# A change to a kernel

A Trainium2 kernel in raw Bass. Each change is traced through the code before it is run; then its result is given, and at the end why.

## The inputs

From the reference program:

~~~python
D_MODEL = 1024
BATCH = 1
SEQ = 256
DEPTH = 2
N_A_LAYERS = DEPTH // 2
N_B_LAYERS = DEPTH - N_A_LAYERS
A_HEADS = 4
A_QK_DIM = D_MODEL // 2 // A_HEADS
A_V_DIM = D_MODEL // A_HEADS
A_CHUNK = 64
GATE_SOFTCAP = 15.0
A_IN_DIM = 2 * A_HEADS * A_QK_DIM + 2 * A_HEADS * A_V_DIM + 2 * A_HEADS
B_GROUPS = ((128, 1), (512, 4), (2048, 16))
N_GROUPS = len(B_GROUPS)
B_HEAD_DIM = 64
B_HEADS = D_MODEL // B_HEAD_DIM
B_BLOCK = 128
REL_BUCKETS = 32
REL_MAX_DIST = 2048
D_FF = 2816
CONV_WIDTH = 3
EPS = 1e-6
kernel_name = "yoco_mlstm_dilated_attn_convffn"
_drawn_inputs = setup_inputs
def setup_inputs(seed: int = 0) -> dict:
    key = jax.random.key(seed)
    ks = jax.random.split(key, 20)
    f32 = jnp.float32
    nrm = lambda k, s, sc: jax.random.normal(k, s, f32) * sc
    att_w = N_GROUPS * B_HEADS * B_HEAD_DIM
    return {
        "x": nrm(ks[0], (BATCH, SEQ, D_MODEL), 1.0),
        "a_norm_g": 1.0 + nrm(ks[1], (N_A_LAYERS, D_MODEL), 0.02),
        "a_w_in": nrm(ks[2], (N_A_LAYERS, D_MODEL, A_IN_DIM), D_MODEL ** -0.5),
        "a_b_if": jnp.concatenate([nrm(ks[3], (N_A_LAYERS, A_HEADS), 0.1),
                                   3.0 + 3.0 * jax.random.uniform(ks[4], (N_A_LAYERS, A_HEADS), f32)], axis=-1),
        "a_hnorm_g": 1.0 + nrm(ks[5], (N_A_LAYERS, A_HEADS, A_V_DIM), 0.02),
        "a_w_out": nrm(ks[6], (N_A_LAYERS, A_HEADS * A_V_DIM, D_MODEL), (A_HEADS * A_V_DIM) ** -0.5),
        "kv_norm_g": 1.0 + nrm(ks[7], (D_MODEL,), 0.02),
        "w_kv": nrm(ks[8], (D_MODEL, 2 * att_w), D_MODEL ** -0.5),
        "b_norm_g": 1.0 + nrm(ks[9], (N_B_LAYERS, D_MODEL), 0.02),
        "b_w_q": nrm(ks[10], (N_B_LAYERS, D_MODEL, att_w), D_MODEL ** -0.5),
        "b_w_out": nrm(ks[11], (N_B_LAYERS, B_HEADS * B_HEAD_DIM, D_MODEL), (B_HEADS * B_HEAD_DIM) ** -0.5),
        "rel_bias": nrm(ks[12], (REL_BUCKETS, N_GROUPS * B_HEADS), 0.5),
        "f_norm_g": 1.0 + nrm(ks[13], (DEPTH, D_MODEL), 0.02),
        "f_w_up": nrm(ks[14], (DEPTH, D_MODEL, 2 * D_FF), D_MODEL ** -0.5),
        "f_conv_w": nrm(ks[15], (DEPTH, CONV_WIDTH, 2 * D_FF), CONV_WIDTH ** -0.5),
        "f_conv_b": nrm(ks[16], (DEPTH, 2 * D_FF), 0.01),
        "f_w_down": nrm(ks[17], (DEPTH, D_FF, D_MODEL), D_FF ** -0.5),
        "final_norm_g": 1.0 + nrm(ks[18], (D_MODEL,), 0.02),
    }
def setup_inputs(seed=0):
    import zlib
    import numpy as np
    out = dict(_drawn_inputs(seed))
    spreads = {}
    factors = {'a_hnorm_g': 4.619,
     'kv_norm_g': 8.0,
     'b_norm_g': 8.0,
     'f_norm_g': 2.861,
     'f_conv_b': 5.929,
     'final_norm_g': 2.901}
    for name, (base, spread) in spreads.items():
        noise = np.random.default_rng([zlib.crc32(name.encode()), seed]).standard_normal(out[name].shape)
        drawn = base * np.exp(spread * noise) if base else spread * noise
        out[name] = __import__('jax').numpy.asarray(drawn.astype(out[name].dtype))
    for name, factor in factors.items():
        out[name] = (out[name] * factor).astype(out[name].dtype)
    return out
~~~

## The kernel

This version passes the check below. Parts that the changes do not touch are left out, as marked.

~~~python
from contextlib import ExitStack
import concourse.bass as bass
import numpy as np
from concourse import mybir
P = 128
D = 1024
S = 256
KD = D // P
NT = S // P
CW = 256
SLOT = KD * CW
RING = 3
AH, DK, DV = 4, 128, 256
FF = 2816
KF = FF // P
PAIRS = FF // CW
NG, BH, DH = 3, 16, 64
HB = CW // DH
NHB = BH // HB
EPS = 1e-6
CAP = 15.0
BUCKETS, MAXD = 32, 2048
GROUPS = ((128, 1), (512, 4), (2048, 16))
DIST = 384
MASKED = -1e30
DOWN_K = ((0, 8), (8, 16), (16, 22))
U_IN, U_AOUT = 0, 12
U_UP0, U_DOWN0 = 16, 38
U_QKV, U_BOUT = 50, 86
U_UP1, U_DOWN1 = 90, 112
U_END = 124
T_IN, T_AOUT = 0, 12
T_UP0, T_DOWN0 = 16, 38
T_QKV, T_BOUT = 42, 78
T_UP1, T_DOWN1 = 82, 104
E_UP0, E_QKV, E_UP1, E_END = 24, 68, 140, 184
FB = (2, 3, 0, 1)
V_A, V_KV, V_B, V_F0, V_F1, V_FIN, V_HN = range(0, 56, 8)
V_CONV = 56
V_END = V_CONV + 2 * 4 * 2 * KF
BODY = (("q", 1), ("k", 1), ("q", 2), ("k", 2), ("v", 0), ("v", 1), ("v", 2), ("q", 0), ("k", 0))
U_BODY = 52
F32 = mybir.dt.float32
F32R = mybir.dt.float32r
ALU = mybir.AluOpType
ACT = mybir.ActivationFunctionType
def distance_tables():
    dist = 255 - np.arange(DIST)
    exact = BUCKETS // 2
    d = np.maximum(dist, 0)
    ratio = np.log(np.maximum(d, 1) / exact) / np.log(MAXD / exact)
    large = np.minimum(exact + (ratio * (BUCKETS - exact)).astype(np.int64), BUCKETS - 1)
    bucket = np.where(d < exact, d, large)
    onehot = (bucket[None, :] == np.arange(BUCKETS)[:, None]).astype(np.float32)
    mask = np.stack([np.where((dist >= 0) & (dist % dil == 0) & (dist <= win), 0.0, MASKED)
                     for win, dil in GROUPS]).astype(np.float32)
    group = np.repeat(np.eye(NG, dtype=np.float32), BH, axis=1)
    return onehot, mask, group
def build(nc, xT, vectors, b_if, a_w_in, a_w_out, w_kv, b_w_q, b_w_out, rel_bias, f_w_up,
          f_w_down, onehot, mask, group, out):
    ctx = ExitStack()
    with ctx:
        sems = {}
        def sem(name):
            sems[name] = ctx.enter_context(nc.semaphore(name))
            return sems[name]
        at = [(int(nc.sbuf_base) + 63) // 64 * 64]
        def place(name, shape, dt=F32, arena=None):
            cur = at if arena is None else arena
            n = 4
            for s in shape[1:]:
                n *= s
            t = nc.alloc_sbuf_tensor_at(name, shape, dt, offset=cur[0])
            cur[0] += (n + 63) // 64 * 64
            return t
        raw = [place(f"raw{s}", [P, SLOT]) for s in range(RING)]
        whi = [place(f"whi{s}", [P, KD, CW], F32R) for s in range(RING)]
        wlo = [place(f"wlo{s}", [P, KD, CW], F32R) for s in range(RING)]
        X = place("X", [P, KD, S])
        xsA = place("xsA", [P, KD, 2, S], F32R)
# ... lines 81 to 95 left out
        wg = place("wg", [P, KD, 2 * AH], F32, ar)
        wgh = place("wgh", [P, KD, 2 * AH], F32R, ar)
# ... lines 98 to 120 left out
        EE = place("EE", [P, AH, 384], F32, ar)
        SD = place("SD", [P, AH, 384], F32, ar)
        EB = place("EB", [P, AH, S], F32, ar)
# ... lines 124 to 135 left out
        QT = place("QT", [P, NG, 2, S], F32, ar)
        KT = place("KT", [P, NG, 2, S], F32, ar)
# ... lines 138 to 142 left out
        SB = place("SB", [P, 2, NG * S], F32, ar)
# ... lines 144 to 151 left out
        Y = place("Y", [P, KD, S], F32, ar)
        assert at[0] <= nc.sbuf_usable_end
        bank = [ctx.enter_context(nc.psum_tensor(f"bank{b}", [P, 512], F32)) for b in range(3)]
        two = [ctx.enter_context(nc.psum_tensor(f"banks{b}", [P, 1024], F32)) for b in (34, 56)]
        bank += [two[0][:, 0:512], two[0][:, 512:1024], two[1][:, 0:512], two[1][:, 512:1024]]
        bank.append(ctx.enter_context(nc.psum_tensor("bank7", [P, 512], F32)))
        bvd = nc.dram_tensor("bias_by_distance", (NG * BH, DIST), F32, kind="Internal")
        raw_in = [sem(f"raw_in{s}") for s in range(RING)]
        hi_done = [sem(f"hi_done{s}") for s in range(RING)]
        lo_done = [sem(f"lo_done{s}") for s in range(RING)]
        w_used = [sem(f"w_used{s}") for s in range(RING)]
        x_in = [sem("x_in0"), sem("x_in1")]
        v_in, c_in, g_in = sem("v_in"), sem("c_in"), sem("g_in")
        bv_out, bi_in, y_out = sem("bv_out"), [sem(f"bi_in{h}") for h in range(HB)], sem("y_out")
        consts = sem("consts")
        bt_done, bt_copied = sem("bt_done"), sem("bt_copied")
        tile_done = sem("tile_done")
        ev_done = sem("ev_done")
        x_new = sem("x_new")
        sq_done = sem("sq_done")
        acc_zero = sem("acc_zero")
        acc_done = sem("acc_done")
        xhi_done = sem("xhi_done")
        xlo_done = sem("xlo_done")
        warm = sem("warm")
        ss_done = sem("ss_done")
        root_done, rstd_done = sem("root_done"), sem("rstd_done")
        wgh_done, wgl_done, gtm_done = sem("wgh_done"), sem("wgl_done"), sem("gtm_done")
        gtt_done = sem("gtt_done")
        gates_ps, gseq, gact = sem("gates_ps"), sem("gseq"), sem("gact")
# ... lines 182 to 202 left out
        block = ctx.enter_context(nc.Block())
        def rnd(n, i=0, step=0):
            return n // RING + i * (step // RING) if step else n // RING
        def ge(eng, s, v):
            if not (isinstance(v, int) and v <= 0):
                eng.wait_ge(s, v)
        def col(c):
            return vcols[:, c:c + 1]
        def head_out(hb, h, part):
            rows = slice((h % 2) * DH, (h % 2 + 1) * DH)
            dst = aTs[rows, bass.ds(hb * 2 + h // 2, 1), part, :]\
                .rearrange("p a (b t) -> p (a b) t", b=NT)
            src = bank[(7, 4)[h // 2]][rows, (h % 2) * S:(h % 2 + 1) * S]\
                .rearrange("p (b t) -> p b t", b=NT)[:, :, ::-1]
            return dst, src
        def n_v(n):
            last, j = divmod(n - U_BODY, 27)
            return last * 18 + 2 * (j - 4)
        def conv_col(layer, tap, ch):
            return vcols[:, bass.ds(ch + (V_CONV + (4 * layer + tap) * 2 * KF), 1)]
        @block.sync
        def _(sp):
            def load(n, i, step, src, nk):
                s = n % RING
                if n >= RING:
                    sp.wait_ge(lo_done[s], rnd(n, i, step))
                sp.dma_start(raw[s][:, 0:nk * CW].rearrange("p (k c) -> p k c", c=CW),
                             src).then_inc(raw_in[s], 16)
            def cols(w, c):
                return w.rearrange("(k p) n -> p k n", p=P)[:, :, bass.ds(c, CW)]
            w_in = a_w_in[0]
            for u in range(12):
                load(U_IN + u, 0, 0, cols(w_in, u * CW), KD)
                if u == 0:
                    for half in range(2):
                        ks = slice(4 * half, 4 * half + 4)
                        sp.dma_start(X[:, ks, :], xT[:, ks, :]).then_inc(x_in[half], 16)
            for u in range(4):
                load(U_AOUT + u, 0, 0, cols(a_w_out[0], u * CW), KD)
            def ffn(layer, u_up, u_down):
                w = f_w_up[layer]
                def pair(n, i, step, p):
                    load(n, i, step, cols(w, p * CW), KD)
                    load(n + 1, i, step, cols(w, p * CW + FF), KD)
                pair(u_up, 0, 0, 0)
                with sp.Fori(0, 3) as i:
                    for j in range(3):
                        pair(u_up + 2 + 2 * j, i, 6, i * 3 + (1 + j))
                pair(u_up + 20, 0, 0, PAIRS - 1)
                wd = f_w_down[layer].rearrange("(k p) n -> p k n", p=P)
                with sp.Fori(0, 4) as i:
                    for j, (k0, k1) in enumerate(DOWN_K):
                        load(u_down + j, i, 3, wd[:, k0:k1, bass.ds(i * CW, CW)], k1 - k0)
            ffn(0, U_UP0, U_DOWN0)
            def block_unit(n, i, step, hb, kind, g):
                w = b_w_q[0] if kind == "q" else w_kv
                load(n, i, step, cols(w, hb * CW + (g + NG * (kind == "v")) * D), KD)
            block_unit(U_QKV, 0, 0, 0, "q", 0)
            block_unit(U_QKV + 1, 0, 0, 0, "k", 0)
# ... lines 262 to 269 left out
            for q in range(4):
                sp.wait_ge(yn_done, 2 * q + 2)
                sp.dma_start(out[:, 2 * q:2 * q + 2, :], Y[:, 2 * q:2 * q + 2, :])\
                    .then_inc(y_out, 16)
            sp.wait_ge(y_out, 16 * 4)
            sp.wait_ge(bv_out, 16)
        @block.gpsimd
        def _(pool):
            g = nc.gpsimd
            g.memset(ident[:], 0.0).then_inc(consts, 1)
            g.memset(sel[:], 0.0).then_inc(consts, 1)
            g.memset(ones[:], 1.0).then_inc(consts, 1)
            g.memset(epsc[:], EPS).then_inc(consts, 1)
            g.memset(onec[:], 1.0).then_inc(consts, 1)
            g.memset(gones[:], 1.0).then_inc(consts, 1)
            pool.wait_ge(consts, 6)
            g.affine_select(out=ident[:], in_=ident[:], compare_op=ALU.not_equal, fill=1.0, base=0,
                            pattern=[[-1, P]], channel_multiplier=1).then_inc(consts, 1)
            g.affine_select(out=sel[:], in_=sel[:], compare_op=ALU.not_equal, fill=1.0, base=0,
                            pattern=[[-1, AH], [0, P]], channel_multiplier=1).then_inc(consts, 1)
            def lo(n, i=0, step=0):
                s = n % RING
                pool.wait_ge(hi_done[s], rnd(n, i, step) + 1)
                g.tensor_tensor(wlo[s][:, :, :], raw[s][:, :].rearrange("p (k c) -> p k c", c=CW),
                                whi[s][:, :, :].bitcast(F32), ALU.subtract).then_inc(lo_done[s], 1)
            for n in range(U_IN, 6):
                if n % RING:
                    lo(n)
            pool.wait_ge(dm_exp, 2 * AH)
            g.affine_select(out=EE[:, :, 0:S], in_=EE[:, :, 0:S], compare_op=ALU.is_ge, fill=0.0,
                            base=0, pattern=[[0, AH], [1, S]], channel_multiplier=-1)\
                .then_inc(dm_done, 1)
            g.affine_select(out=EE[:, :, S:384], in_=EE[:, :, S:384], compare_op=ALU.is_ge,
                            fill=0.0, base=0, pattern=[[0, AH], [1, P]], channel_multiplier=-1)\
                .then_inc(dm_done, 1)
            with pool.Fori(0, (U_END - 7) // RING) as i:
                for n in (7, 8):
                    lo(n, i, RING)
        @block.scalar
        def _(act):
            a = nc.scalar
            def hi(n, i=0, step=0, k0=0, k1=KD):
                s = n % RING
                act.wait_ge(raw_in[s], (rnd(n, i, step) + 1) * 16)
                if n >= RING:
                    act.wait_ge(w_used[s], rnd(n, i, step))
                o = a.activation(whi[s][:, k0:k1, :], raw[s][:, k0 * CW:k1 * CW]
                                 .rearrange("p (k c) -> p k c", c=CW), ACT.Copy)
                if k1 == KD:
                    o.then_inc(hi_done[s], 1)
            def post(k, q, sets, i=0, dq=0):
                if q < KD:
                    act.wait_ge(x_in[k // 4], 16)
                else:
                    act.wait_ge(x_new, q + i * dq + (1 - KD))
                if q >= 2:
                    act.wait_ge(acc_done, q + i * dq - 1)
                for dst, gain in sets:
                    a.activation(dst[:, bass.ds(k, 1), 0, :], X[:, bass.ds(k, 1), :], ACT.Copy,
                                 scale=vcols[:, bass.ds(k + gain, 1)]).then_inc(xhi_done, 1)
                a.activation(sq[:, q % 2, :], X[:, bass.ds(k, 1), :].rearrange("p a t -> p (a t)"),
                             ACT.Square).then_inc(sq_done, 1)
            def warm_root():
                a.activation(wroot[:, :], epsc[:, :], ACT.Sqrt).then_inc(warm, 1)
            def root_of(s, width, b):
                act.wait_ge(ss_done, s + 1)
                if s:
                    act.wait_ge(rstd_done, s)
                a.activation(rstd[:, 0:width], bank[b][:, 0:width], ACT.Sqrt, bias=epsc[:, 0:1],
                             scale=1.0 / D).then_inc(root_done, 1)
            def gate(k):
                act.wait_ge(ev_done, 16 + k + 1)
                a.activation(sig[:, k, :], sig[:, k, :], ACT.Sigmoid).then_inc(sig_done, 1)
            def m_hi(k):
                act.wait_ge(hg_done, k + 1)
                a.activation(xsB[:, k, 0, :], hm[:, k // 2, k % 2, :], ACT.Copy)\
                    .then_inc(mhi_done, 1)
            act.dma_start(vcols[:, :], vectors).then_inc(v_in, 16)
            act.dma_start(wg[:, :, :], a_w_in[0].rearrange("(k p) n -> p k n", p=P)
                          [:, :, 12 * CW:12 * CW + 2 * AH]).then_inc(g_in, 16)
            act.dma_start(bif[:, :], b_if).then_inc(g_in, 16)
            act.dma_start(oh[:], onehot).then_inc(c_in, 16)
            act.dma_start(mk[:], mask).then_inc(c_in, 16)
            act.dma_start(gs[:], group).then_inc(c_in, 16)
            act.dma_start(rb[:], rel_bias).then_inc(c_in, 16)
            act.wait_ge(consts, 8)
            warm_root()
            hi(0)
            act.wait_ge(v_in, 16)
            for k in range(KD):
                post(k, k, ((xsA, V_A),))
            hi(1)
            root_of(0, S + NT, 7)
            hi(2)
            act.wait_ge(g_in, 32)
            a.activation(wgh[:, :, :], wg[:, :, :], ACT.Copy).then_inc(wgh_done, 1)
            for u in range(12):
                if u == 3:
                    act.wait_ge(gseq, 2)
                    a.activation(gt[:, :, :], gz[:, :, :], ACT.Tanh, scale=1.0 / CAP).then_inc(gact, 1)
                    act.wait_ge(gact, 1)
                    a.activation(gp[:, :], gt[:, 1, :], ACT.Exp, scale=-CAP).then_inc(gact, 1)
                    act.wait_ge(gact, 2)
                    a.activation(gl[:, :], gp[:, :], ACT.Ln, bias=onec[0:AH, 0:1])\
                        .then_inc(gact, 1)
                    act.wait_ge(bt_copied, 1)
                    act.dma_start(bvd.ap(), bv[:, :]).then_inc(bv_out, 16)
                    act.wait_ge(gseq, 6)
                    a.activation(gx[:, :], gd[:, :], ACT.Exp).then_inc(gates_done, 1)
                if u == 5:
                    for b in range(2):
                        act.wait_ge(eb_done, b + 1)
                        a.activation(EB[:, 2 * b:2 * b + 2, :],
                                     bank[(3, 7)[b]][:, :].rearrange("p (h t) -> p h t", h=2),
                                     ACT.Copy).then_inc(eb_copied, 1)
                    for e in range(2 * AH):
                        h, st = divmod(e, 2)
# ... lines 387 to 412 left out
            for u in range(4):
# ... lines 414 to 418 left out
                hi(U_AOUT + u + 3)
            def ffn(layer, u_up, e_up, u_down, q0, sets, s):
                f0, p0 = 4 * PAIRS * layer, PAIRS * layer
                def first_tap(p, g):
                    for c in range(2):
                        j = 2 * g + c
                        act.wait_ge(ev_done, 4 * p + (e_up + j + 1))
                        ge(act, mul_done if g else silu_done, p + p0)
                        ch = p * 2 + (KF * g + c)
                        a.activation(cb[:, j, :], ub[:, j, 2:S + 2], ACT.Identity,
                                     scale=conv_col(layer, 2, ch), bias=conv_col(layer, 3, ch))\
                            .then_inc(t1_done, 1)
                def h_hi(p):
                    act.wait_ge(mul_done, p + (p0 + 1))
                    a.activation(hs[:, bass.ds(p * 2, 2), 0, :], hb_[:, :, :], ACT.Copy)\
                        .then_inc(hhi_done, 1)
                def pair(n, p, i, step, first):
                    if first:
                        root_of(s, S, 6)
                    hi(n + 3, i, step)
                    first_tap(p, 0)
                    if not first:
                        h_hi(p - 1)
                    hi(n + 4, i, step)
                    first_tap(p, 1)
                    act.wait_ge(cB_done, 4 * p + (f0 + 2))
                    ge(act, mul_done, p + p0)
                    a.activation(gb[:, :, :], cb[:, 0:2, :], ACT.Silu).then_inc(silu_done, 1)
                pair(u_up, 0, 0, 0, True)
                with act.Fori(0, 3) as i:
                    for j in range(3):
                        pair(u_up + 2 + 2 * j, i * 3 + (1 + j), i, 6, False)
                pair(u_up + 20, PAIRS - 1, 0, 0, False)
                h_hi(PAIRS - 1)
                with act.Fori(0, 3) as i:
                    hi(u_down + 3, i, 3)
                    hi(u_down + 4, i, 3)
                    for c in range(2):
                        post(i * 2 + c, q0 + c, sets, i, 2)
                    hi(u_down + 5, i, 3)
                for n in (12, 13):
                    if u_down + n < U_END:
                        hi(u_down + n)
                warm_root()
                for k in (6, 7):
                    post(k, q0 + k, sets)
                if u_down + 14 < U_END:
                    hi(u_down + 14)
            ffn(0, U_UP0, E_UP0, U_DOWN0, 16, ((xsA, V_KV), (xsB, V_B)), 1)
            def block(i, step, last):
                n0 = U_BODY + (27 if last else 0)
                hb = NHB - 1 if last else i
                def load_bias(h):
                    src = bass.AP(bvd, (hb * HB + h) * DIST, [[1, P], [BH * DIST, NG], [1, S]])
                    act.dma_start(Bi[:, h % 2, :, :], src).then_inc(bi_in[h], 16)
                def soft(s):
                    h, tt = divmod(s, 2)
                    w = NG * P * (1 + tt)
                    act.wait_ge(nmx_done, hb * 8 + (s + 1))
                    a.activation(SB[:, s % 2, 0:w], SB[:, s % 2, 0:w], ACT.Exp,
                                 bias=nmx[:, s:s + 1], accum_out=lsum[:, s:s + 1])\
                        .then_inc(exp_done, 1)
                def v_hi(j, c):
                    if c:
                        act.wait_ge(w_used[(n0 + j) % RING], rnd(n0 + j, i, step) + 1)
                    else:
                        act.wait_ge(tile_done, hb * 9 + (T_QKV + 2 + j + 1))
                    a.activation(Vh[:, c, BODY[j][1], :], bank[(2 * (2 + j) + c) % 3][:, 0:S],
                                 ACT.Copy, scale=rstd[:, S + c:S + c + 1]).then_inc(vhi_done, 1)
                def p_hi(s):
                    h, tt = divmod(s, 2)
                    act.wait_ge(tr_done, hb * 8 + (s + 1))
                    a.activation(PTh[:, h, :, tt:2 * tt + 1, :],
                                 two[1][:, 0:NG * (1 + tt) * P]
                                 .rearrange("p (g b q) -> p g b q", g=NG, b=1 + tt), ACT.Copy)\
                        .then_inc(pthi_done, 1)
                def a_hi(h):
                    act.wait_ge(pv_done, hb * 2 + (h // 2 + 1))
                    a.activation(*head_out(hb, h, 0), ACT.Copy).then_inc(ahi_done, 1)
                act.wait_ge(bv_out, 16)
                load_bias(0)
# ... lines 500 to 529 left out
            for u in range(4):
                if u == 3:
                    warm_root()
                for c in range(2):
                    k = 2 * u + c
                    post(k, 24 + k, ((xsB, V_F1),))
                hi(U_BOUT + u + 3)
            ffn(1, U_UP1, E_UP1, U_DOWN1, 32, (), 3)
            root_of(4, S, 6)
        @block.vector
        def _(dve):
            v = nc.vector
            def lo(n, i=0, step=0, k0=0, k1=KD):
                if n % RING or n >= U_END:
                    return
                dve.wait_ge(hi_done[0], rnd(n, i, step) + 1)
                o = v.tensor_tensor(wlo[0][:, k0:k1, :],
                                    raw[0][:, k0 * CW:k1 * CW].rearrange("p (k c) -> p k c", c=CW),
                                    whi[0][:, k0:k1, :].bitcast(F32), ALU.subtract)
                if k1 == KD:
                    o.then_inc(lo_done[0], 1)
            def acc_clear(q):
                if q:
                    dve.wait_ge(ss_done, q // 8)
                v.memset(acc[:, :], 0.0).then_inc(acc_zero, 1)
                dve.wait_ge(acc_zero, q // 8 + 1)
            def post(k, q, x0, sets, i=0, dq=0):
                for m, (dst, gain) in enumerate(sets):
                    dve.wait_ge(xhi_done, x0 + m + 1 + i * (dq * len(sets)))
                    v.scalar_tensor_tensor(dst[:, bass.ds(k, 1), 1, :], X[:, bass.ds(k, 1), :],
                                           vcols[:, bass.ds(k + gain, 1)],
                                           dst[:, bass.ds(k, 1), 0, :].bitcast(F32),
                                           ALU.mult, ALU.subtract).then_inc(xlo_done, 1)
                dve.wait_ge(sq_done, q + i * dq + 1)
                ge(dve, acc_done, q + i * dq)
                v.tensor_tensor(acc[:, :], acc[:, :], sq[:, q % 2, :], ALU.add)\
                    .then_inc(acc_done, 1)
            def gated(k):
                dve.wait_ge(sig_done, k + 1)
                dve.wait_ge(hn_done, k // 2 + 1)
                hk = hm[:, k // 2, k % 2, :]
                v.scalar_tensor_tensor(hk, hk, col(V_HN + k), sig[:, k, :], ALU.mult, ALU.mult)\
                    .then_inc(hg_done, 1)
            def m_lo(k):
                dve.wait_ge(mhi_done, k + 1)
                v.tensor_tensor(xsB[:, k, 1, :], hm[:, k // 2, k % 2, :],
                                xsB[:, k, 0, :].bitcast(F32), ALU.subtract).then_inc(mlo_done, 1)
            def rstd_of(s, width):
                dve.wait_ge(root_done, s + 1)
                v.reciprocal(rstd[:, 0:width], rstd[:, 0:width]).then_inc(rstd_done, 1)
                dve.wait_ge(rstd_done, s + 1)
            def complete(c, m, n, i=0, step=0):
                if c:
                    dve.wait_ge(w_used[n % RING], rnd(n, i, step) + 1)
                else:
                    dve.wait_ge(tile_done, m + 1)
            def residual(k, c, m, n, b, i=0, step=0):
                complete(c, m, n, i, step)
                xk = X[:, bass.ds(k, 1), :].rearrange("p a t -> p (a t)")
                v.tensor_tensor(xk, xk, bank[b][:, 0:S], ALU.add).then_inc(x_new, 1)
            acc_clear(0)
            lo(0)
            dve.wait_ge(v_in, 16)
            for k in range(KD):
                dve.wait_ge(x_in[k // 4], 16)
                post(k, k, k, ((xsA, V_A),))
            rstd_of(0, S + NT)
            dve.wait_ge(wgh_done, 1)
            v.tensor_tensor(wgl[:, :, :], wg[:, :, :], wgh[:, :, :].bitcast(F32), ALU.subtract)\
                .then_inc(wgl_done, 1)
            for u in range(12):
                lo(u + 2)
                if u == 2:
                    dve.wait_ge(gates_ps, 1)
                    for tt in range(NT):
                        v.tensor_scalar(gtm[:, tt, :], bank[3][:, tt * 2 * AH:(tt + 1) * 2 * AH],
                                        rstd[:, S + tt:S + tt + 1], None, ALU.mult)\
                            .then_inc(gtm_done, 1)
                if u == 3:
# ... lines 609 to 611 left out
                    for j in range(2):
                        v.tensor_scalar(gz[:, j, :], bank[4][0:AH, j * S:(j + 1) * S],
                                        bif[:, j:j + 1], None, ALU.add).then_inc(gseq, 1)
                    dve.wait_ge(gact, 3)
                    v.tensor_tensor_scan(gn[:, :], gones[:, :], gl[:, :], 0.0, ALU.mult, ALU.add)\
# ... lines 617 to 623 left out
                    dve.wait_ge(gseq, 5)
                    v.tensor_tensor(gd[:, :], gn[:, :], gm[:, :], ALU.subtract).then_inc(gseq, 1)
                if u == 5:
                    dve.wait_ge(ct_done, 1)
                    v.tensor_copy(cS[:, :, :].rearrange("p s h -> p (s h)"),
                                  bank[4][:, 0:NT * AH]).then_inc(cs_done, 1)
                    dve.wait_ge(cs_done, 1)
                    for h in range(AH):
                        dve.wait_ge(mb_done, 2 * (h // 2) + 2)
                        m = bank[5 + h // 2][:, (h % 2) * S:(h % 2 + 1) * S]
                        v.tensor_scalar(EE[:, h, 0:S], m, cS[:, 0, h:h + 1], 0.0,
                                        ALU.subtract, ALU.max).then_inc(ee_done, 1)
                        v.tensor_scalar(EE[:, h, S:384], m[:, P:S], cS[:, 1, h:h + 1], 0.0,
                                        ALU.subtract, ALU.max).then_inc(ee_done, 1)
                if u == 6:
                    for h in range(AH):
# ... lines 640 to 686 left out
            for k in range(4, KD):
                m_lo(k)
            def outproj(u0, t0, q0, x0, sets):
                acc_clear(q0)
                for u in range(4):
                    lo(u0 + u + 2)
                    for c in range(2):
                        residual(2 * u + c, c, t0 + u, u0 + u, c)
                    for c in range(2):
                        dve.wait_ge(x_new, q0 + 2 * u + c + 1 - KD)
                        post(2 * u + c, q0 + 2 * u + c, x0 + 2 * u + c, sets)
            outproj(U_AOUT, T_AOUT, 8, 8, ((xsA, V_F0),))
            def ffn(layer, u_up, t_up, u_down, t_down, q0, x0, sets, s):
                f0, p0 = 4 * PAIRS * layer, PAIRS * layer
                def read_out(p, g, n, i, step):
                    for c in range(2):
                        j = 2 * g + c
                        complete(c, p * 2 + (t_up + g), n + g, i, step)
                        ge(dve, cB_done, 4 * p + (f0 - 4 + j + 1))
                        v.tensor_tensor(ub[:, j, 2:S + 2], bank[FB[j]][:, 0:S], rstd[:, 0:S], ALU.mult)\
                            .then_inc(ev_done, 1)
# ... lines 708 to 720 left out
                def product(p):
                    dve.wait_ge(silu_done, p + (p0 + 1))
                    dve.wait_ge(cB_done, 4 * p + (f0 + 4))
                    v.tensor_tensor(hb_[:, :, :], gb[:, :, :], cb[:, 2:4, :], ALU.mult)\
                        .then_inc(mul_done, 1)
                def h_lo(p):
                    dve.wait_ge(hhi_done, p + (p0 + 1))
                    v.tensor_tensor(hs[:, bass.ds(2 * p, 2), 1, :], hb_[:, :, :],
                                    hs[:, bass.ds(2 * p, 2), 0, :].bitcast(F32), ALU.subtract)\
                        .then_inc(hlo_done, 1)
# ... lines 731 to 754 left out
                def column(i, n, ii, step, last):
                    lo(n + 2, ii, step)
                    lo(n + 3, ii, step)
                    lo(n + 4, ii, step)
                    m = 6 if last else 0
                    for c in range(2):
                        residual(i * 2 + c, c, i + t_down, n + 2, 4 + c, ii, step)
                    for c in range(2):
                        dve.wait_ge(x_new, q0 + m + c + 1 - KD + ii * (0 if last else 2))
                        post(i * 2 + c, q0 + m + c, x0 + (m + c) * len(sets), sets, ii,
                             0 if last else 2)
# ... lines 766 to 773 left out
                def evac(j, c):
                    if j < 7 or not last:
                        read_qkv(n0 + j, i, step, hb * 9 + (2 + j), 2 + j, c, *BODY[j])
# ... lines 777 to 794 left out
                def normed(s):
                    w = NG * P * (1 + s % 2)
                    dve.wait_ge(exp_done, hb * 8 + (s + 1))
                    v.reciprocal(linv[:, s:s + 1], lsum[:, s:s + 1]).then_inc(linv_done, 1)
                    dve.wait_ge(linv_done, hb * 8 + (s + 1))
                    v.tensor_scalar(SB[:, s % 2, 0:w], SB[:, s % 2, 0:w], linv[:, s:s + 1], None,
                                    ALU.mult).then_inc(p_done, 1)
                def p_lo(s):
                    h, tt = divmod(s, 2)
                    dve.wait_ge(pthi_done, hb * 8 + (s + 1))
                    v.tensor_tensor(PTl[:, h, :, tt:2 * tt + 1, :],
                                    two[1][:, 0:NG * (1 + tt) * P]
                                    .rearrange("p (g b q) -> p g b q", g=NG, b=1 + tt),
                                    PTh[:, h, :, tt:2 * tt + 1, :].bitcast(F32), ALU.subtract)\
                        .then_inc(ptlo_done, 1)
                def a_lo(h):
                    dve.wait_ge(ahi_done, hb * HB + (h + 1))
                    dst, src = head_out(hb, h, 1)
                    v.tensor_tensor(dst, src, head_out(hb, h, 0)[0].bitcast(F32), ALU.subtract)\
                        .then_inc(alo_done, 1)
# ... lines 815 to 865 left out
                v.scalar_tensor_tensor(Y[:, k, :], X[:, k, :], col(V_FIN + k), rstd[:, 0:S],
                                       ALU.mult, ALU.mult).then_inc(yn_done, 1)
        @block.tensor
        def _(pe):
            t_ = nc.tensor
            def three(ps, hi_w, lo_w, hi_x, lo_x, first, last):
                t_.matmul(ps, hi_w, hi_x, start=first, stop=False)
                t_.matmul(ps, hi_w, lo_x, start=False, stop=False)
                return t_.matmul(ps, lo_w, hi_x, start=False, stop=last)
            def unit(n, xs, banks, i=0, step=0, ks=(0, KD), ktot=KD, wait_bank=(), k_wait=None, skip=0,
                     token_major=False):
                s = n % RING
                pe.wait_ge(lo_done[s], rnd(n, i, step) + 1)
                k0, k1 = ks
                order = [(k, c) for k in range(k0, k1) for c in range(2)] if k_wait else \
                    [(k, c) for c in range(2) for k in range(k0, k1)]
                order = [(k, c) for k, c in order if k >= skip]
                for k, c in order:
                    if k_wait and c == 0:
                        k_wait(k)
                    if k == k0 and c < len(wait_bank) and wait_bank[c] is not None:
                        ge(pe, *wait_bank[c])
                    cs = slice(c * P, (c + 1) * P)
                    first, last = k == 0, k == ktot - 1
                    kk = k - k0
                    if token_major:
                        ps = bank[banks[c]][:, 0:CW]
                        t_.matmul(ps, xs[:, k, 0, cs], whi[s][:, kk, :], start=first, stop=False)
                        t_.matmul(ps, xs[:, k, 0, cs], wlo[s][:, kk, :], start=False, stop=False)
                        mm = t_.matmul(ps, xs[:, k, 1, cs], whi[s][:, kk, :], start=False,
                                       stop=last)
                    else:
                        mm = three(bank[banks[c]][:, 0:S], whi[s][:, kk, cs], wlo[s][:, kk, cs],
                                   xs[:, k, 0, :], xs[:, k, 1, :], first, last)
                    if (k, c) == order[-1]:
                        mm.then_inc(w_used[s], 1)
                    elif last:
                        mm.then_inc(tile_done, 1)
            def sums(s, b, tokens):
                pe.wait_ge(acc_done, 8 * (s + 1))
                mm = t_.matmul(bank[b][:, 0:S], ones[:], acc[:, :], start=True, stop=True)
                if tokens:
                    for tt in range(NT):
                        mm = t_.matmul(bank[b][:, S + tt:S + tt + 1], acc[:, tt * P:(tt + 1) * P],
                                       ones[:, 0:1], start=True, stop=True)
                mm.then_inc(ss_done, 1)
            pe.wait_ge(consts, 8)
            for u in range(12):
                t = 2 * u
                waits = [(ev_done, t + c - 2) for c in range(2)]
                unit(U_IN + u, xsA, [t % 3, (t + 1) % 3], wait_bank=waits,
                     k_wait=(lambda k: pe.wait_ge(xlo_done, k + 1)) if u == 0 else None,
                     token_major=4 <= u < 8)
                if u == 0:
                    sums(0, 7, True)
                if u == 1:
                    pe.wait_ge(wgl_done, 1)
                    for tt in range(NT):
                        ps = bank[3][:, tt * 2 * AH:(tt + 1) * 2 * AH]
                        ts_ = slice(tt * P, (tt + 1) * P)
                        for k in range(KD):
                            t_.matmul(ps, xsA[:, k, 0, ts_], wgh[:, k, :], start=k == 0, stop=False)
                            t_.matmul(ps, xsA[:, k, 0, ts_], wgl[:, k, :], start=False, stop=False)
                            mm = t_.matmul(ps, xsA[:, k, 1, ts_], wgh[:, k, :], start=False,
                                           stop=k == KD - 1)
                    mm.then_inc(gates_ps, 1)
# ... lines 932 to 981 left out
                if u in (7, 9):
                    for h in (0, 1) if u == 7 else (2, 3):
# ... lines 984 to 987 left out
                        if h % 2:
                            mm.then_inc(hss_done, 1)
            def outproj(u0, e0, xs, k_wait, q0, skip=0):
                pe.wait_ge(ev_done, e0)
                for u in range(4):
                    unit(u0 + u, xs, [0, 1],
                         wait_bank=[(x_new, q0 - KD + 2 * u + c - 1) for c in range(2)] if u else (),
                         k_wait=None if u else k_wait, skip=0 if u else skip)
            def ffn(u_up, e_up, u_down, p0, xs, x0, q0, s):
                def pair(n, p, i, step, first):
                    for g in range(2):
                        if first:
                            waits = [(x_new, q0 - KD - 1 + c) for c in range(2)] if g else ()
                        else:
                            waits = [(ev_done, 4 * p + (e_up - 4 + 2 * g + c + 1)) for c in range(2)]
                        unit(n + g, xs, FB[2 * g:2 * g + 2], i, step, wait_bank=waits,
                             k_wait=(lambda k: pe.wait_ge(xlo_done, x0 + k + 1))
                             if first and not g else None)
                        if first and not g:
                            sums(s, 6, False)
                pair(u_up, 0, 0, 0, True)
                with pe.Fori(0, 3) as i:
                    for j in range(3):
                        pair(u_up + 2 + 2 * j, i * 3 + (1 + j), i, 6, False)
                pair(u_up + 20, PAIRS - 1, 0, 0, False)
                with pe.Fori(0, 4) as i:
                    for j, ks in enumerate(DOWN_K):
                        pe.wait_ge(hlo_done, p0 + ks[1] // 2)
                        unit(u_down + j, hs, [4, 5], i, 3, ks, KF,
                             wait_bank=[(x_new, i * 2 + (q0 - KD + c - 1)) for c in range(2)]
                             if j == 0 else ())
            outproj(U_AOUT, E_UP0, xsB, lambda k: pe.wait_ge(mlo_done, k + 1), 8)
            ffn(U_UP0, E_UP0, U_DOWN0, 0, xsA, 8, 16, 1)
            def tile_of(n, i, step, ev, u, c, kind, k_wait=None, midway=None):
                s = n % RING
                if c == 0:
                    pe.wait_ge(lo_done[s], rnd(n, i, step) + 1)
                pe.wait_ge(ev_done, ev + (c - 2))
                ps = bank[(2 * u + c) % 3][:, 0:CW]
                cs = slice(c * P, (c + 1) * P)
                xs = xsB if kind == "q" else xsA
                for k in range(KD):
                    if k_wait and c == 0:
                        k_wait(k)
                    if midway and k == KD // 2:
                        midway()
# ... lines 1034 to 1042 left out
            def block(i, step, last):
                n0 = U_BODY + (27 if last else 0)
                hb = NHB - 1 if last else i
                def tile(j, c, midway=None):
                    if j < 7 or not last:
                        tile_of(n0 + j, i, step, hb * 18 + (E_QKV + 2 * (2 + j)), 2 + j, c,
                                BODY[j][0], midway=midway)
                    elif midway:
                        midway()
# ... lines 1052 to 1064 left out
                def turned(s):
                    tt = s % 2
                    pe.wait_ge(p_done, hb * 8 + (s + 1))
                    if s:
                        pe.wait_ge(ptlo_done, hb * 8 + s)
                    for b in range(NG * (1 + tt)):
                        mm = t_.transpose(two[1][:, b * P:(b + 1) * P],
                                          SB[:, s % 2, b * P:(b + 1) * P], ident[:])
                    mm.then_inc(tr_done, 1)
                def mixed(c, midway=None):
                    pe.wait_ge(ptlo_done, hb * 8 + (4 * c + 4))
                    if c == 0:
# ... lines 1077 to 1089 left out
                    mm.then_inc(pv_done, 1)
                def projected(k0, k1, midway=None):
                    s = U_BOUT % RING
                    pe.wait_ge(lo_done[s], rnd(U_BOUT) + 1)
                    pe.wait_ge(alo_done, HB * (NHB - 1))
                    pe.wait_ge(ev_done, E_UP1)
                    for k in range(k0, k1):
                        if midway and k == k0 + 2:
                            midway()
                        for c in range(2):
                            cs = slice(c * P, (c + 1) * P)
                            three(bank[c][:, 0:S], whi[s][:, k, cs], wlo[s][:, k, cs],
                                  aTs[:, k, 0, :], aTs[:, k, 1, :], k == 0, False)
# ... lines 1103 to 1119 left out
            for u in range(2):
                for c in range(2):
                    tile_of(U_QKV + u, 0, 0, E_QKV + 2 * u, u, c, "qk"[u],
                            (lambda k: pe.wait_ge(xlo_done, 16 + 2 * k + 2)) if u == 0 else None)
                if u == 0:
                    sums(2, 7, True)
            with pe.Fori(0, NHB - 1) as i:
                block(i, 9, False)
            block(0, 0, True)
            outproj(U_BOUT, E_UP1, aTs, lambda k: pe.wait_ge(alo_done, 2 * k + 2), 24,
                    2 * (NHB - 1))
            ffn(U_UP1, E_UP1, U_DOWN1, PAIRS, xsB, 32, 32, 3)
            sums(4, 6, False)
def laid_out(inputs):
    def cols(a):
        return np.asarray(a).reshape(-1, P).T
    g = {n: np.asarray(a) for n, a in inputs.items()}
# ... lines 1137 to 1149 left out
def kernel(**inputs):
    import concourse.bacc as bacc
    from concourse.bass_utils import run_bass_kernel_spmd
    nc = bacc.Bacc("TRN2", target_bir_lowering=False, num_devices=1)
    arrays = laid_out(inputs)
    args = [nc.dram_tensor(f"in_{n}", a.shape, mybir.dt.from_np(a.dtype), kind="ExternalInput").ap()
            for n, a in arrays.items()]
    out = nc.dram_tensor("out", (P, KD, S), F32, kind="ExternalOutput").ap()
    build(nc, *args, out)
    r = run_bass_kernel_spmd(nc, [{f"in_{n}": a for n, a in arrays.items()}], core_ids=[0])
    return np.ascontiguousarray(r.results[0]["out"].transpose(2, 1, 0).reshape(1, S, D))
~~~

## The check

Each version is built for the chip and then run in the instruction-level simulator with its race detector on. The run must end, and the outputs must be finite and agree with the reference within bounds. A version can fail by a data race, a semaphore race, a deadlock, NaN or inf, wrong values, a read of memory that it has not written, or a refusal by the build. The simulator fills memory that was never written with NaN and refuses most reads of bytes that still belong to an earlier tile.

## Change 1, to the kernel above

~~~diff
--- before.py
+++ after.py
@@ -34,6 +34,7 @@
 T_QKV, T_BOUT = 42, 78
 T_UP1, T_DOWN1 = 82, 104
 E_UP0, E_QKV, E_UP1, E_END = 24, 68, 140, 184
+SHARE = 5
 FB = (2, 3, 0, 1)
 V_A, V_KV, V_B, V_F0, V_F1, V_FIN, V_HN = range(0, 56, 8)
 V_CONV = 56
@@ -161,6 +162,8 @@
         lo_done = [sem(f"lo_done{s}") for s in range(RING)]
         w_used = [sem(f"w_used{s}") for s in range(RING)]
         x_in = [sem("x_in0"), sem("x_in1")]
+        first_in, first_hi, first_lo = sem("first_in"), sem("first_hi"), sem("first_lo")
+        share_lo = sem("share_lo")
         v_in, c_in, g_in = sem("v_in"), sem("c_in"), sem("g_in")
         bv_out, bi_in, y_out = sem("bv_out"), [sem(f"bi_in{h}") for h in range(HB)], sem("y_out")
         consts = sem("consts")
@@ -231,12 +234,18 @@
             def cols(w, c):
                 return w.rearrange("(k p) n -> p k n", p=P)[:, :, bass.ds(c, CW)]
             w_in = a_w_in[0]
-            for u in range(12):
+            for half in range(2):
+                ks = slice(4 * half, 4 * half + 4)
+                sp.dma_start(X[:, ks, :], xT[:, ks, :]).then_inc(x_in[half], 16)
+            for half in range(2):
+                sp.dma_start(raw[0][:, half * SLOT // 2:(half + 1) * SLOT // 2]
+                             .rearrange("p (k c) -> p k c", c=CW),
+                             cols(w_in, 0)[:, 4 * half:4 * half + 4, :])\
+                    .then_inc(raw_in[0] if half else first_in, 16)
+            for u in range(1, 12):
+                if u == 4:
+                    sp.wait_ge(share_lo, 1)
                 load(U_IN + u, 0, 0, cols(w_in, u * CW), KD)
-                if u == 0:
-                    for half in range(2):
-                        ks = slice(4 * half, 4 * half + 4)
-                        sp.dma_start(X[:, ks, :], xT[:, ks, :]).then_inc(x_in[half], 16)
             for u in range(4):
                 load(U_AOUT + u, 0, 0, cols(a_w_out[0], u * CW), KD)
             def ffn(layer, u_up, u_down):
@@ -287,14 +296,16 @@
                             pattern=[[-1, P]], channel_multiplier=1).then_inc(consts, 1)
             g.affine_select(out=sel[:], in_=sel[:], compare_op=ALU.not_equal, fill=1.0, base=0,
                             pattern=[[-1, AH], [0, P]], channel_multiplier=1).then_inc(consts, 1)
-            def lo(n, i=0, step=0):
+            def lo(n, i=0, step=0, k0=0):
                 s = n % RING
                 pool.wait_ge(hi_done[s], rnd(n, i, step) + 1)
-                g.tensor_tensor(wlo[s][:, :, :], raw[s][:, :].rearrange("p (k c) -> p k c", c=CW),
-                                whi[s][:, :, :].bitcast(F32), ALU.subtract).then_inc(lo_done[s], 1)
+                g.tensor_tensor(wlo[s][:, k0:KD, :],
+                                raw[s][:, k0 * CW:SLOT].rearrange("p (k c) -> p k c", c=CW),
+                                whi[s][:, k0:KD, :].bitcast(F32), ALU.subtract)\
+                    .then_inc(lo_done[s], 1)
             for n in range(U_IN, 6):
                 if n % RING:
-                    lo(n)
+                    lo(n, k0=SHARE if n == 1 else 0)
             pool.wait_ge(dm_exp, 2 * AH)
             g.affine_select(out=EE[:, :, 0:S], in_=EE[:, :, 0:S], compare_op=ALU.is_ge, fill=0.0,
                             base=0, pattern=[[0, AH], [1, S]], channel_multiplier=-1)\
@@ -317,18 +328,18 @@
                                  .rearrange("p (k c) -> p k c", c=CW), ACT.Copy)
                 if k1 == KD:
                     o.then_inc(hi_done[s], 1)
-            def post(k, q, sets, i=0, dq=0):
-                if q < KD:
-                    act.wait_ge(x_in[k // 4], 16)
-                else:
-                    act.wait_ge(x_new, q + i * dq + (1 - KD))
-                if q >= 2:
-                    act.wait_ge(acc_done, q + i * dq - 1)
+            def gained(k, sets):
                 for dst, gain in sets:
                     a.activation(dst[:, bass.ds(k, 1), 0, :], X[:, bass.ds(k, 1), :], ACT.Copy,
                                  scale=vcols[:, bass.ds(k + gain, 1)]).then_inc(xhi_done, 1)
+            def squared(k, q):
                 a.activation(sq[:, q % 2, :], X[:, bass.ds(k, 1), :].rearrange("p a t -> p (a t)"),
                              ACT.Square).then_inc(sq_done, 1)
+            def post(k, q, sets, i=0, dq=0):
+                act.wait_ge(x_new, q + i * dq + (1 - KD))
+                act.wait_ge(acc_done, q + i * dq - 1)
+                gained(k, sets)
+                squared(k, q)
             def warm_root():
                 a.activation(wroot[:, :], epsc[:, :], ACT.Sqrt).then_inc(warm, 1)
             def root_of(s, width, b):
@@ -345,24 +356,35 @@
                 a.activation(xsB[:, k, 0, :], hm[:, k // 2, k % 2, :], ACT.Copy)\
                     .then_inc(mhi_done, 1)
             act.dma_start(vcols[:, :], vectors).then_inc(v_in, 16)
+            act.wait_ge(consts, 8)
+            warm_root()
+            act.wait_ge(v_in, 16)
+            for k in range(KD):
+                if k % 4 == 0:
+                    act.wait_ge(x_in[k // 4], 16)
+                gained(k, ((xsA, V_A),))
+            act.wait_ge(first_in, 16)
+            a.activation(whi[0][:, 0:4, :], raw[0][:, 0:4 * CW]
+                         .rearrange("p (k c) -> p k c", c=CW), ACT.Copy).then_inc(first_hi, 1)
+            hi(0, k0=4)
+            for k in range(4):
+                ge(act, acc_done, k - 1)
+                squared(k, k)
             act.dma_start(wg[:, :, :], a_w_in[0].rearrange("(k p) n -> p k n", p=P)
                           [:, :, 12 * CW:12 * CW + 2 * AH]).then_inc(g_in, 16)
+            hi(1)
+            for k in range(4, KD):
+                act.wait_ge(acc_done, k - 1)
+                squared(k, k)
             act.dma_start(bif[:, :], b_if).then_inc(g_in, 16)
+            hi(2)
+            root_of(0, S + NT, 7)
+            act.wait_ge(g_in, 32)
+            a.activation(wgh[:, :, :], wg[:, :, :], ACT.Copy).then_inc(wgh_done, 1)
             act.dma_start(oh[:], onehot).then_inc(c_in, 16)
             act.dma_start(mk[:], mask).then_inc(c_in, 16)
             act.dma_start(gs[:], group).then_inc(c_in, 16)
             act.dma_start(rb[:], rel_bias).then_inc(c_in, 16)
-            act.wait_ge(consts, 8)
-            warm_root()
-            hi(0)
-            act.wait_ge(v_in, 16)
-            for k in range(KD):
-                post(k, k, ((xsA, V_A),))
-            hi(1)
-            root_of(0, S + NT, 7)
-            hi(2)
-            act.wait_ge(g_in, 32)
-            a.activation(wgh[:, :, :], wg[:, :, :], ACT.Copy).then_inc(wgh_done, 1)
             for u in range(12):
                 if u == 3:
                     act.wait_ge(gseq, 2)
@@ -553,17 +575,21 @@
                     dve.wait_ge(ss_done, q // 8)
                 v.memset(acc[:, :], 0.0).then_inc(acc_zero, 1)
                 dve.wait_ge(acc_zero, q // 8 + 1)
-            def post(k, q, x0, sets, i=0, dq=0):
+            def gained(k, x0, sets, i=0, dq=0):
                 for m, (dst, gain) in enumerate(sets):
                     dve.wait_ge(xhi_done, x0 + m + 1 + i * (dq * len(sets)))
                     v.scalar_tensor_tensor(dst[:, bass.ds(k, 1), 1, :], X[:, bass.ds(k, 1), :],
                                            vcols[:, bass.ds(k + gain, 1)],
                                            dst[:, bass.ds(k, 1), 0, :].bitcast(F32),
                                            ALU.mult, ALU.subtract).then_inc(xlo_done, 1)
+            def added(q, i=0, dq=0):
                 dve.wait_ge(sq_done, q + i * dq + 1)
                 ge(dve, acc_done, q + i * dq)
                 v.tensor_tensor(acc[:, :], acc[:, :], sq[:, q % 2, :], ALU.add)\
                     .then_inc(acc_done, 1)
+            def post(k, q, x0, sets, i=0, dq=0):
+                gained(k, x0, sets, i, dq)
+                added(q, i, dq)
             def gated(k):
                 dve.wait_ge(sig_done, k + 1)
                 dve.wait_ge(hn_done, k // 2 + 1)
@@ -588,11 +614,24 @@
                 xk = X[:, bass.ds(k, 1), :].rearrange("p a t -> p (a t)")
                 v.tensor_tensor(xk, xk, bank[b][:, 0:S], ALU.add).then_inc(x_new, 1)
             acc_clear(0)
-            lo(0)
             dve.wait_ge(v_in, 16)
             for k in range(KD):
-                dve.wait_ge(x_in[k // 4], 16)
-                post(k, k, k, ((xsA, V_A),))
+                if k % 4 == 0:
+                    dve.wait_ge(x_in[k // 4], 16)
+                gained(k, k, ((xsA, V_A),))
+            dve.wait_ge(first_hi, 1)
+            v.tensor_tensor(wlo[0][:, 0:4, :], raw[0][:, 0:4 * CW]
+                            .rearrange("p (k c) -> p k c", c=CW),
+                            whi[0][:, 0:4, :].bitcast(F32), ALU.subtract).then_inc(first_lo, 1)
+            lo(0, k0=4)
+            for k in range(4):
+                added(k)
+            dve.wait_ge(hi_done[1], 1)
+            v.tensor_tensor(wlo[1][:, 0:SHARE, :], raw[1][:, 0:SHARE * CW]
+                            .rearrange("p (k c) -> p k c", c=CW),
+                            whi[1][:, 0:SHARE, :].bitcast(F32), ALU.subtract).then_inc(share_lo, 1)
+            for k in range(4, KD):
+                added(k)
             rstd_of(0, S + NT)
             dve.wait_ge(wgh_done, 1)
             v.tensor_tensor(wgl[:, :, :], wg[:, :, :], wgh[:, :, :].bitcast(F32), ALU.subtract)\
@@ -875,7 +914,8 @@
             def unit(n, xs, banks, i=0, step=0, ks=(0, KD), ktot=KD, wait_bank=(), k_wait=None, skip=0,
                      token_major=False):
                 s = n % RING
-                pe.wait_ge(lo_done[s], rnd(n, i, step) + 1)
+                if n:
+                    pe.wait_ge(lo_done[s], rnd(n, i, step) + 1)
                 k0, k1 = ks
                 order = [(k, c) for k in range(k0, k1) for c in range(2)] if k_wait else \
                     [(k, c) for c in range(2) for k in range(k0, k1)]
@@ -909,12 +949,20 @@
                         mm = t_.matmul(bank[b][:, S + tt:S + tt + 1], acc[:, tt * P:(tt + 1) * P],
                                        ones[:, 0:1], start=True, stop=True)
                 mm.then_inc(ss_done, 1)
+            def first_wait(k):
+                pe.wait_ge(xlo_done, k + 1)
+                if k == 0:
+                    pe.wait_ge(first_lo, 1)
+                elif k == 4:
+                    pe.wait_ge(lo_done[0], 1)
             pe.wait_ge(consts, 8)
             for u in range(12):
                 t = 2 * u
+                if u == 1:
+                    pe.wait_ge(share_lo, 1)
                 waits = [(ev_done, t + c - 2) for c in range(2)]
                 unit(U_IN + u, xsA, [t % 3, (t + 1) % 3], wait_bank=waits,
-                     k_wait=(lambda k: pe.wait_ge(xlo_done, k + 1)) if u == 0 else None,
+                     k_wait=None if u else first_wait,
                      token_major=4 <= u < 8)
                 if u == 0:
                     sums(0, 7, True)
~~~

### Trace

1. Hunks in order.
- Constant `SHARE = 5`.
- New semaphores `first_in`, `first_hi`, `first_lo`, `share_lo`.
- Sync: X halves go first; unit 0 arrives as two DMAs into `raw[0]`, incrementing `first_in` and `raw_in[0]`; loop `range(1, 12)` with a wait on `share_lo` at u == 4.
- Pool: `lo` takes `k0`; n == 1 starts at k = 5.
- Scalar: `post` is split into `gained` and `squared`; the prologue is reordered; the wg, bif and constant DMAs move later.
- Vector: `post` is split into `gained` and `added`; prologue reordered; two extra subtractions into `wlo[0][:, 0:4]` and `wlo[1][:, 0:5]`.
- Tensor: `unit` skips its `lo_done` wait for n == 0; `first_wait` replaces the lambda; `share_lo` is awaited before unit 1.

2. Shapes. SLOT = 8*256 = 2048. `half * SLOT // 2` gives columns 0:1024 and 1024:2048, each rearranged to k = 4, c = 256, matching `cols(w_in, 0)[:, 4*half:4*half+4, :]`. `raw[0][:, 0:4 * CW]` is 0:1024. Pool's `raw[s][:, k0 * CW:SLOT]` with k0 = 5 is 1280:2048, so k = 3, matching `whi[1][:, 5:8, :]`. Vector covers 0:1280, k = 5. Together they fill all eight k of `wlo[1]`, disjointly. All these operands are SBUF on Vector, Pool or Scalar, in the same dtypes as the earlier forms.

3. Can `raw_in[0]` counts go wrong? Half 1 gives 16, and `hi(0, k0=4)` waits for (0+1)*16 = 16 and reads only k 4:8. The low half waits on `first_in` 16. Each semaphore has one DMA in flight, and the Trainium skill's DMA page says the full 16 means all data landed. Load 3 adds 16 to reach 32, which `hi(3)` expects. Load 3 is issued only after `sp.wait_ge(lo_done[s], rnd(n, i, step))` = 1, which follows `hi_done[0]` and hence the first wait. No foreign increment can meet it.

4. Does load 3 overwrite `raw[0]` while the low half is still read? Vector issues the low subtraction (inc `first_lo`), then `lo(0, k0=4)`, which increments `lo_done[0]`. The Trainium skill's PSUM page calls the Vector and Scalar queues strict FIFO, and its Vector page has the next op start after the previous pipe drains, so the earlier read is finished by then. Scalar's low read is additionally covered by `dve.wait_ge(first_hi, 1)`. The order holds.

5. Does load 4 overwrite `raw[1]` under Vector's share? Pool's `lo_done[1]` alone would not cover Vector's read of 0:1280. The line `if u == 4: sp.wait_ge(share_lo, 1)` precedes load 4, whose own wait covers Pool's 1280:2048. Load 7 and later come in the same queue, and Vector touches slot 1 no more.

6. `whi[1]` and `wlo[1]` reuse. `hi(4)` waits `w_used[1]` 1, posted by unit 1. Unit 1 runs after `pe.wait_ge(share_lo, 1)` and `lo_done[1]` 1. Both readers of `whi[1]` and both writers of `wlo[1]` are therefore done before `hi(4)` and Pool's `lo(4)`. Vector's `hi_done[1]` >= 1 can be met only by hi(1), since hi(4) sits behind this chain.

7. Unit 0 on Tensor. With `k_wait` set, order is k outer, c inner. At k = 0 it waits `xlo_done` 1 and `first_lo` 1; at k = 4 `xlo_done` 5 and `lo_done[0]` 1; at k = 7 `xlo_done` 8. For k 0..3 `whi[0]` was written before `first_hi`, which Vector awaited before `first_lo`. `lo_done[0]` cannot reach 2 earlier, as hi(3) needs `w_used[0]` 1. Bank waits are -2 and -1, skipped by `ge`. Later calls pass nonzero integer n, keeping their wait.

8. `gained`: Scalar waits `v_in` and `x_in[0]` before k = 0, `x_in[1]` before k = 4; `xhi_done` reaches 8. Vector waits `xhi_done` k+1, after its own v_in and x_in waits. With i = 0, dq = 0 the formula is x0+1, so the counts are 1..8. Slices `xsA[k]` are separate per k.

9. The two-slot `sq`. `squared(0)`, `squared(1)`: waits -1 and 0, skipped. `squared(2)` waits `acc_done` 1, meaning added(0) has read slot 0; `squared(3)` waits 2. Later `squared(4)` waits 3 and `squared(7)` waits 6, so added(5) has freed slot 1. Vector's `added(q)` waits `sq_done` q+1 and `acc_done` q. `acc` was cleared with a wait on `acc_zero`. Sums total 8 before `sums` starts.

10. A cycle between Scalar and Vector? Scalar: gained 0..7, low hi, high hi, squared 0..3, hi(1), squared 4..7, hi(2), root. Vector: gained, two lows, added 0..3, share, added 4..7, `rstd_of`. Squared(2) needs added(0), which needs hi(0), already issued. Squared(6) needs added(4), behind the share, which needs hi(1), issued earlier. hi(2) needs load 2, which waits on nothing. `root_of(0)` needs `ss_done` 1, from acc_done 8 after unit 0, whose inputs are all ready. Sync's wait at u == 4 needs only the share. Every edge points backwards.

11. The moved DMAs. `g_in` reaches 32 from wg and bif, both before `act.wait_ge(g_in, 32)`. The four `c_in` loads follow `wgh`; Scalar's path to them needs Tensor only through sums(0), and the printed Tensor and Vector code up to that point has no `c_in` wait. Consumers of oh, mk, gs and rb, and the placement of those tiles, are in left-out lines; no guess is made. `warm_root` still follows `consts` 8, and `epsc` is written.

12. Later `post` on Scalar drops its q branches. Printed callers have q 16, 24, 32 and above, for which the old branches gave the same two waits. The q = 8 call is left out; at q = 8 the waits are x_new 1 and acc_done 7, also as before. Vector's `post` composes the same two parts. The bodies of `block`, `scores`, `taps`, `read_qkv`, `mixed` and `tile_of`, where omitted, are untouched.

13. Weighing: no fault was found. The riskiest new access is Vector's read of `raw[1]` and `whi[1]` beside Pool, closed for the refill by `sp.wait_ge(share_lo, 1)` and for reuse by Tensor's `share_lo` wait before unit 1. The residual risk is the unseen `c_in` consumers. The forecast is that the version will pass.

Verdict before the run: it passes the check (chance of passing: 91 in 100).

### Result

The version passed the check.

## Why change 1 passed

A near version failed with a data race:

~~~text
RaceCondition: Single-core race (core 0)
WRITE(raw1_50) without proper synchronization with prior op READ(raw1_50) which is DVE instruction #16, but this WRITE is only synchronized with DVE instructions through #13. The current op is SDMA packets on HWDGE queue of SP (qSPDynamicHW) engines 0,1,2,3,4,5,6,7,8,9,10,11,12,13,14,15 (#7 on engine 0).
Prior Instruction I-1977 : DVE TensorTensor wait:S[hi_done1]>=1 out=[dt.float32r@wlo1_56_set:[[2048, 128], [1, 1280]]] in=[dt.float32@raw1_50_set:[[2048, 128], [1, 1280]], dt.float32@whi1_53_set:[[2048, 128], [1, 1280]]] op=AluOpType.subtract  update:S[share_lo]++1
[cut]
~~~

From that version to this one:

~~~diff
--- before.py
+++ after.py
@@ -244,4 +244,6 @@
                     .then_inc(raw_in[0] if half else first_in, 16)
             for u in range(1, 12):
+                if u == 4:
+                    sp.wait_ge(share_lo, 1)
                 load(U_IN + u, 0, 0, cols(w_in, u * CW), KD)
             for u in range(4):
@@ -331,13 +333,12 @@
                     a.activation(dst[:, bass.ds(k, 1), 0, :], X[:, bass.ds(k, 1), :], ACT.Copy,
                                  scale=vcols[:, bass.ds(k + gain, 1)]).then_inc(xhi_done, 1)
-            def squared(k, q, i=0, dq=0):
-                if q >= 2:
-                    act.wait_ge(acc_done, q + i * dq - 1)
+            def squared(k, q):
                 a.activation(sq[:, q % 2, :], X[:, bass.ds(k, 1), :].rearrange("p a t -> p (a t)"),
                              ACT.Square).then_inc(sq_done, 1)
             def post(k, q, sets, i=0, dq=0):
                 act.wait_ge(x_new, q + i * dq + (1 - KD))
+                act.wait_ge(acc_done, q + i * dq - 1)
                 gained(k, sets)
-                squared(k, q, i, dq)
+                squared(k, q)
             def warm_root():
                 a.activation(wroot[:, :], epsc[:, :], ACT.Sqrt).then_inc(warm, 1)
@@ -368,4 +369,5 @@
             hi(0, k0=4)
             for k in range(4):
+                ge(act, acc_done, k - 1)
                 squared(k, k)
             act.dma_start(wg[:, :, :], a_w_in[0].rearrange("(k p) n -> p k n", p=P)
@@ -373,4 +375,5 @@
             hi(1)
             for k in range(4, KD):
+                act.wait_ge(acc_done, k - 1)
                 squared(k, k)
             act.dma_start(bif[:, :], b_if).then_inc(g_in, 16)
~~~

`raw[1]` now has two subtracting readers, besides Scalar's copy in `hi(1)`. Pool subtracts k 5 to 7 of unit 1 and increments `lo_done[1]`; Vector subtracts k 0 to 4 and increments only `share_lo`. The wait inside `load` for n = 4 is `lo_done[1]` >= 1, which of the two subtractions covers Pool's alone. The line that also covers Vector is `if u == 4: sp.wait_ge(share_lo, 1)`, ahead of the refill of `raw[1]`.

The near version lacks just that wait among the ordering edges that differ: its `squared` held the same `acc_done` waits inside, so those hunks only move them. Its message names the pair: an SP DMA write of raw1 against the Vector subtraction that updates `share_lo`, DVE #16.

Counted from one (memset, eight `gained`, two slot-0 subtractions, four `added`), the share is #16 and added(1) is #13. The bound of #13 likely came through squared(3), which waits for `acc_done` 2, then `hi(1)`, Pool's `lo(1)` and `lo_done[1]`.

The deciding rule, from message and code: a refill must be ordered after every engine that reads the slot. For the matmuls, `pe.wait_ge(share_lo, 1)` before unit 1 covers Vector's part of `wlo[1]`, and through `w_used[1]` the reuse of `whi[1]`; a version without it was not run.

On a chip. No chip run of this version is shown, and a pass in the simulator leaves that open.

The trace in hindsight. The forecast was right. Step 5 decided it: it saw that Pool's `lo_done[1]` leaves Vector's 0:1280 uncovered and closed it with the `share_lo` wait, the exact race of the near version. Step 4 overstates: "has the next op start after the previous pipe drains"; the Vector page adds that a next op that is not held starts earlier. Its conclusion stands in the simulator, whose message counts Vector instructions as synchronized "through #13", in queue order. The other counts hold when recounted, among them 16 then 32 for `raw_in[0]` and the `acc_done` waits 1 to 6. Step 11 left the `c_in` consumers open and step 12 the left-out q = 8 call; the pass settles both for the simulator.

To carry over. When one ring slot's read is split between two engines with separate semaphores, check that the refill DMA waits for both, and that the consumer of the result does too.
